# A change to a kernel

A Trainium2 kernel in raw Bass. Each change is traced through the code before it is run; then its result is given, and at the end why.

## The inputs

From the reference program:

~~~python
D_MODEL = 1024
BATCH = 1
SEQ = 256
DEPTH = 2
D_CONV = D_MODEL // 2
D_POOL = D_MODEL // 2
CONV_K = 31
POOL_WINDOWS = (2, 4, 8, 16)
N_POOL_GROUPS = len(POOL_WINDOWS)
POOL_GROUP = D_POOL // N_POOL_GROUPS
POOL_OUT_GROUP = D_MODEL // N_POOL_GROUPS
N_BRANCHES = 2
D_IN = 2 * D_CONV + D_POOL + N_BRANCHES * D_MODEL
N_EXPERT_GROUPS = 4
EXPERTS_PER_GROUP = 8
N_EXPERTS = N_EXPERT_GROUPS * EXPERTS_PER_GROUP
TOP_K = 2
D_EXPERT = D_MODEL // 4
N_MOD = 6
EPS = 1e-6
HEAD_DIM = 64
N_HEADS = D_MODEL // HEAD_DIM
SWA_Q_HEADS = N_HEADS // 2
SWA_KV_HEADS = max(1, SWA_Q_HEADS // 4)
MOBA_HEADS = N_HEADS - SWA_Q_HEADS
SWA_WIDTH = SWA_Q_HEADS * HEAD_DIM
SWA_KV_WIDTH = SWA_KV_HEADS * HEAD_DIM
MOBA_WIDTH = MOBA_HEADS * HEAD_DIM
MIX_WIDTH = SWA_WIDTH + MOBA_WIDTH
IN_COLS = SWA_WIDTH + 2 * SWA_KV_WIDTH + 3 * MOBA_WIDTH
SWA_WINDOW = 128
SWA_BLOCK = 128
MOBA_BLOCK = 256
MOBA_TOPK = 3
MOBA_Q_CHUNK = 128
T5_BUCKETS = 32
T5_MAX_DIST = 128
N_MOD_2 = 9
def setup_inputs(seed=0):
    out = dict(first_inputs(seed))
    for name, value in second_inputs(seed + 1).items():
        if name != "x":
            out[name + "_2"] = value
    return out
def setup_inputs(seed=0):
    import zlib
    import numpy as np
    out = dict(_drawn_inputs(seed))
    spreads = {}
    factors = {'conv_b': 4.547,
     'conv_ln_g': 3.743,
     'conv_ln_b': 7.085,
     'b_conv_out': 5.677,
     'b_router_group': 27.118,
     'b_router_expert': 6.597,
     'mix_b_in_2': 5.396,
     'attn_sinks_2': 4.4,
     'group_gain_2': 7.184,
     'ada_b_2': 2.836}
    for name, (base, spread) in spreads.items():
        noise = np.random.default_rng([zlib.crc32(name.encode()), seed]).standard_normal(out[name].shape)
        drawn = base * np.exp(spread * noise) if base else spread * noise
        out[name] = __import__('jax').numpy.asarray(drawn.astype(out[name].dtype))
    for name, factor in factors.items():
        out[name] = (out[name] * factor).astype(out[name].dtype)
    return out
~~~

## The kernel

This version passes the check below. Parts that the changes do not touch are left out, as marked.

~~~python
import math
from contextlib import ExitStack
import numpy as np
import concourse.bass as bass
from concourse import mybir
F32 = mybir.dt.float32
ALU = mybir.AluOpType
ACT = mybir.ActivationFunctionType
X = mybir.AxisListType.X
P = 128
T = 256
D = 1024
KD = D // P
TH = T // P
L = 2
EPS = 1e-6
DC = 512
KC = DC // P
TAPS = 31
# ... lines 20 to 22 left out
GRP = 4
EPG = 8
NE = GRP * EPG
# ... lines 26 to 33 left out
UNITS_FF = 2816 // 256
RING = 4
BUF = 3 * KD * 256
COLS = 768
AC = COLS // P
# ... lines 39 to 51 stand in the diff
ROWS_1 = dict(norm1=(0, 8), ada=(8, 48), conv_b=(56, 4), ln_g=(60, 4), ln_b=(64, 4), out_b=(68, 8),
              pool_s=(76, 8), norm2=(84, 8))
NR_1 = 92
ROWS_2 = dict(ada=(0, 72), pre=(72, 24), post=(96, 24))
NR_2 = 120
ROWS_3 = dict(q=(0, 4), k=(4, 1), qb=(5, 4), kb=(9, 4), gain=(13, 8))
NR_3 = 21
# ... lines 59 to 65 left out
def build(nc, a, out, scratch):
    with ExitStack() as ctx:
        def sb(name, shape):
            return ctx.enter_context(nc.sbuf_tensor(name, shape, F32))
        def sem(name):
            return ctx.enter_context(nc.semaphore(name))
# ... lines 72 to 79 left out
        acc = sb("acc", [P, 2, COLS])
# ... lines 81 to 83 left out
        ones = sb("ones", [P, P])
# ... lines 85 to 88 left out
        mod = sb("mod", [P, 72])
        gs = sb("gs", [P, KD])
        cvec = sb("cvec", [P, 2 * KD])
# ... lines 92 to 94 left out
        vbias = sb("vbias", [P, 640])
        sinks = sb("sinks", [P, SWA])
# ... lines 97 to 102 stand in the diff
        ps = ctx.enter_context(nc.psum_tensor("ps", [P, 8, 512], F32))
# ... lines 104 to 137 left out
        pr, at = carve(at, 4, 384)
# ... lines 139 to 145 stand in the diff
        arrived, all_in, layer_go = sem("arrived"), sem("all_in"), sem("layer_go")
        cleared = [sem(n) for n in NAMES] + [sem(n) for n in ("act_own", "dve_own", "pool_own", "pe_own")]
        S = Named(**{n: s for n, s in zip(NAMES, cleared)})
# ... lines 149 to 161 left out
        def turn(blk, l, unit):
# ... lines 163 to 168 stand in the diff
                eng.wait_ge(arrived, (n + 1) * 4)
                eng.sem_inc(all_in, 1)
                first, last = cleared[0].num, cleared[-1].num
                assert last - first == len(cleared) - 1
                eng.sem_clear(range(first, last + 1))
# ... lines 174 to 178 left out
        def wada(unit):
            return ring[:, unit % RING, :].rearrange("p (k n) -> p k n", k=KD)
# ... lines 181 to 184 left out
            return v[:, at:at + n]
# ... lines 186 to 204 stand in the diff
                for g, col in enumerate(groups):
                    cols = slice(col * 256, (col + 1) * 256)
                    last = g == len(groups) - 1
                    parts = ((0, KD),) if not last or len(groups) == 3 else (
                        ((0, 4), (4, 8)) if len(groups) == 2 else THIRDS)
# ... lines 210 to 226 stand in the diff
            sp.dma_start(stg[0:8, 0, :], a.c[0].rearrange("(k p) -> k p", p=P)).then_inc(first_in, 16)
            sp.dma_start(stg[8:16, 0, :], a.c_2[0].rearrange("(k p) -> k p", p=P)).then_inc(first_in, 16)
            sp.dma_start(stg[16:24, 0, :], a.final_norm_g.rearrange("(k p) -> k p", p=P)).then_inc(first_in, 16)
            sp.dma_start(xin, a.x[0].rearrange("(h p) d -> p h d", p=P)).then_inc(first_in, 16)
# ... lines 231 to 239 stand in the diff
                def rows(name, src):
                    at, n = ROWS_1[name]
# ... lines 242 to 257 left out
                sp.dma_start(rb[:, 0:GRP], a.b_router_group[lc, :].to_broadcast([P, GRP])).then_inc(small[0], 16)
                sp.dma_start(rb[:, GRP:NL], a.b_router_expert[lc, :].to_broadcast([P, NE])).then_inc(small[0], 16)
# ... lines 260 to 265 left out
                for half in range(2):
                    cols = slice(half * 512, half * 512 + 512)
                    send(BRANCH_1, wo[:, :, cols], kpn(a.w_conv_out[lc], cols, 0, KC))
                send(BRANCH_1, ring[:, BRANCH_1 % RING, 4 * D:5 * D].rearrange("p (g n) -> p g n", g=KC),
# ... lines 270 to 281 stand in the diff
                    sp.dma_start(dst, src).then_inc(small[1], 16)
# ... lines 283 to 305 left out
                for u in range(3):
                    group_unit(1, l, MIX_2[u], a.mix_w_in_2, [3 * u, 3 * u + 1, 3 * u + 2])
                group_unit(1, l, OUT_2[0], a.mix_w_out_2, [0, 1])
                group_unit(1, l, OUT_2[1], a.mix_w_out_2, [2])
# ... lines 310 to 318 stand in the diff
            sp.wait_ge(fin, 16)
        @block.tensor
        def _(pe):
            own = Own(pe, pe_own)
            mm = nc.tensor.matmul
# ... lines 324 to 329 left out
            def sum_squares(n, parts=1, bank=2):
                for k in range(KD):
                    pe.wait_ge(S.sq, 8 * n + k + 1)
                    half = k * parts // KD
                    per = KD // parts
# ... lines 335 to 344 stand in the diff
                pe.transpose(ps[:, 4, 0:n_a], stg[0:n_a, 0, :], ident[0:n_a, 0:n_a])
# ... lines 346 to 355 left out
            def down(unit, slot, n, out_at, first, final):
                w = wdown(unit)
                for d in range(KD):
                    bank, col, opens = out_at(d)
                    for c in range(2):
                        last = mm(ps[:, bank, col:col + n], w[:, c, d * P:(d + 1) * P],
                                  act[:, slot, c, 0:n], start=(first and c == 0 and opens),
                                  stop=(final and c == 1), skip_group_check=True)
# ... lines 364 to 375 stand in the diff
                        if need > 0:
# ... lines 377 to 384 left out
                def turn_act(e):
# ... lines 386 to 390 left out
                    for w in range(nw):
                        for c in range(2):
                            last = pe.transpose(ps[:, 2, (2 * w + c) * P:(2 * w + c + 1) * P],
# ... lines 394 to 400 stand in the diff
                    for w in range(nw):
                        for c in range(2):
                            for n in range(2):
                                last = mm(ps[:, 4 + 2 * w + n, :], actT[:, e % 2, w, c, :],
# ... lines 405 to 413 stand in the diff
                        for c in range(2):
# ... lines 415 to 420 left out
                for e in range(NE):
                    if e + 1 < NE:
                        up(e + 1, 0, KD // 2)
                    turn_act(e)
# ... lines 425 to 434 stand in the diff
            for k in range(KD):
# ... lines 436 to 439 left out
                                        ident[:])
# ... lines 441 to 467 stand in the diff
                    if g == 0:
# ... lines 469 to 486 left out
                                           lambda k: w3(unit)[:, g, k, c * P:(c + 1) * P], hk)
# ... lines 488 to 494 stand in the diff
                pe.wait_ge(S.ev, 12)
                wait_landed(pe, 0, l, BRANCH_1)
# ... lines 497 to 512 left out
                pe.wait_ge(S.lns, KC)
                for j in range(4):
                    pe.wait_ge(S.yb, 2 * j + 2)
                    for c in range(2):
                        at = (2 * j + c) * P
                        last = project(ps[:, j, c * T:(c + 1) * T], lambda k: wo[:, k, at:at + P],
# ... lines 519 to 525 stand in the diff
                    if j % 2 == 0:
# ... lines 527 to 529 left out
                                       lambda k: w3(unit)[:, j % 2, k, c * P:(c + 1) * P], lambda k: ga[:, k, :])
# ... lines 531 to 537 stand in the diff
                for k in range(KD):
# ... lines 539 to 556 left out
                mm(ps[:, 4, 2 * GRP:3 * GRP], ones[:], og[:, 1, :], start=False, stop=True).then_inc(S.rank, 1)
# ... lines 558 to 597 left out
            boundary(pe, own, L + 1)
            with pe.Fori(0, L) as l:
# ... lines 600 to 612 stand in the diff
                    for k in range(KD):
                        pe.wait_ge(S.h, 16 * f + k + 1)
# ... lines 615 to 647 stand in the diff
                        for c in range(2):
                            last = project(ps[:, bank, c * T:(c + 1) * T],
                                           lambda k: w3(unit)[:, g, k, c * P:(c + 1) * P], hk)
                        last.then_inc(S.mm, 1)
                    m0, m1, m2 = MIX_2
                    wait_landed(pe, 1, l, m0)
                    for b in range(2):
# ... lines 655 to 659 left out
                        last.then_inc(S.mm, 1)
                    project(ps[:, 2, 0:T], lambda k: w3(m0)[:, 2, k, 0:P], hk)
                    for hf in range(TH):
                        last = project(ps[:, 2, T + hf * P:T + (hf + 1) * P],
# ... lines 664 to 670 stand in the diff
                    pair(0, m1, 1, 0)
# ... lines 672 to 678 stand in the diff
                    for hf in range(TH):
                        evicted(S.qk, 4 + hf)
# ... lines 681 to 687 stand in the diff
                            return qa[r:r + HD, i % 4, :], ka[r:r + HD, 0, :], lambda b: va[:, b, r:r + HD]
# ... lines 689 to 693 left out
                    for i in range(NH + 3):
                        if i < NH:
# ... lines 696 to 699 left out
                            mm(ps[:, 4 + i % 2, T:384], q[:, 0:P], k[:, 0:P], start=True, stop=True).then_inc(S.S, 1)
# ... lines 701 to 710 left out
                        if t >= 0:
# ... lines 712 to 716 left out
                            bank = t // 2 % 2
# ... lines 718 to 723 left out
                    for c in range(KD):
# ... lines 725 to 727 left out
                        project(ps[:, 4 + c // 2, c % 2 * T:c % 2 * T + T],
                                lambda k: w3(unit)[:, g, k, c % 2 * P:c % 2 * P + P], lambda k: yT[:, k, :]
# ... lines 730 to 736 stand in the diff
# ... lines 737 to 742 left out
        def _(eng):
            own = Own(eng, act_own)
            act_ = nc.scalar.activation
            def squares(n, src, ready, first, each=1):
                for k in range(KD):
                    if ready is not None:
                        eng.wait_ge(ready, first + k * each)
                    act_(tA[:, k, :], src(k), ACT.Square).then_inc(S.sq, 1)
            def root(n, width=D, bank=2, cols=T):
                eng.wait_ge(S.sum, n + 1)
# ... lines 753 to 759 stand in the diff
            def xk(k):
                return x[:, k, :]
            def gate_silu(slot, banks, n, count):
                eng.wait_ge(S.gu, count)
                act_(silu[:, slot, :, 0:n], ps[:, banks:banks + 2, 0:n], ACT.Silu).then_inc(S.sil, 1)
# ... lines 765 to 773 left out
            def experts(nw):
# ... lines 775 to 780 left out
                for e in range(NE):
# ... lines 782 to 786 left out
                    if e % EPG == EPG - 1:
                        eng.wait_ge(S.down, e + 1)
# ... lines 789 to 793 left out
            act_(cvec[:], ps[:, 4, 0:16], ACT.Silu).then_inc(init_v, 1)
            eng.wait_ge(init_v, 1)
            act_(fvec[:], ps[:, 4, 16:24], ACT.Identity).then_inc(init_v, 1)
# ... lines 797 to 802 left out
            with eng.Fori(0, L) as l:
# ... lines 804 to 826 left out
                for c in range(KC):
                    eng.wait_ge(S.lnz, c + 1)
                    act_(cv[:, c, :], cv[:, c, :], ACT.Silu, bias=row(vA, ROWS_1, "ln_b", c),
                         scale=row(vA, ROWS_1, "ln_g", c)).then_inc(S.lns, 1)
# ... lines 831 to 856 left out
            with eng.Fori(0, L) as l:
# ... lines 858 to 860 left out
                for f in range(2):
# ... lines 862 to 865 left out
                    base = UNITS_FF * f
# ... lines 867 to 870 left out
                    eng.wait_ge(S.down, UNITS_FF * (f + 1))
# ... lines 872 to 881 left out
                    for n, (dst, c0, bank, name) in enumerate(tiles):
                        eng.wait_ge(S.mm, n + 1)
# ... lines 884 to 919 left out
        def _(eng):
            v_ = nc.vector
            own = Own(eng, dve_own)
            def ada_unit(blk, l, unit, n, slot, cond, extra=0):
                wait_landed(eng, blk, l, unit, extra)
# ... lines 925 to 943 stand in the diff
            def normalize(n, p, scale_at, gain):
                own.link(v_.scalar_tensor_tensor(gs[:], mod[:, scale_at:scale_at + KD], 1.0, gain, ALU.add, ALU.mult))
# ... lines 946 to 949 left out
            def product(slot, banks, n, count):
                eng.wait_ge(S.sil, count)
                if not isinstance(count, int) or count >= 3:
                    eng.wait_ge(S.down, count - 2)
                v_.tensor_tensor(act[:, slot, :, 0:n], silu[:, slot, :, 0:n], ps[:, banks:banks + 2, n:2 * n],
                                 ALU.mult).then_inc(S.act, 1)
            def copy_vectors(n_a, n_b):
                eng.wait_ge(S.vec_t, 1)
                own(v_.tensor_copy(vA[:, 0:n_a], ps[:, 4, 0:n_a]))
                own(v_.tensor_copy(vB[:, 0:n_b], ps[:, 4, 128:128 + n_b]))
                own.wait()
            v_.memset(ones[:], 1.0).then_inc(consts, 1)
# ... lines 962 to 964 left out
            eng.wait_ge(init_v, 2)
            for j in range(4):
                last = v_.tensor_copy(xf[:, j * 512:(j + 1) * 512], ps[:, j, :])
            last.then_inc(init_v, 1)
            eng.wait_ge(init_t, 3)
            v_.tensor_tensor(ga.rearrange("p k t -> p (k t)")[0:NH, 0:384], ps[0:NH, 5, 0:384],
# ... lines 971 to 976 stand in the diff
                               ).then_inc(bias_m, 1)
# ... lines 978 to 996 stand in the diff
                    v_.tensor_tensor(vpad[:, 2 * pair:2 * pair + 2, PAD:], sg[:, 2 * pair:2 * pair + 2, :],
                                     ps[:, 2 * pair, :].rearrange("p (c t) -> p c t", c=2), ALU.mult
# ... lines 999 to 1035 left out
                for c in range(KC):
                    v_.tensor_tensor(cv[:, c, :], cv[:, c, :], rstd[:, 0:T], ALU.mult).then_inc(S.lnz, 1)
                for j in range(KD):
                    eng.wait_ge(S.ya_t, j // 2 + 1)
# ... lines 1040 to 1046 stand in the diff
                                            mod[:, 16 + j:17 + j], x[:, j, :], ALU.mult, ALU.add
# ... lines 1048 to 1054 stand in the diff
                lg = rt[:, 0:72].rearrange("p (h n) -> p h n", h=TH)
# ... lines 1056 to 1058 left out
                m1, c1, m2, c2 = (rt[:, 98 + 2 * i:100 + 2 * i] for i in range(4))
# ... lines 1060 to 1067 left out
                slot = rt[:, 280:280 + 2 * WINDOWS_MAX].rearrange("p (w h) -> p w h", h=TH)
# ... lines 1069 to 1090 left out
                eng.sem_inc(S.sel, 1)
# ... lines 1092 to 1117 left out
                v_.tensor_tensor(d2, m2, m1, ALU.subtract).then_inc(S.log, 1)
# ... lines 1119 to 1131 left out
                def experts(nw):
                    eng.wait_ge(S.cs, 1)
                    own.link(v_.tensor_copy(cslot[:, 0:nw, :], ps[:, 4, 0:nw * NE].rearrange("p (w n) -> p w n", w=nw)))
                    def weigh(e):
# ... lines 1136 to 1138 left out
                        for w in range(nw):
                            last = v_.scalar_tensor_tensor(act[:, e % 2, w, :], silu[:, e % 2, w, :],
                                                           cslot[:, w, e:e + 1],
                                                           ps[:, e % 2 if nw == 1 else w, 256:512],
                                                           ALU.mult, ALU.mult)
                        last.then_inc(S.act, 1)
# ... lines 1145 to 1150 stand in the diff
                                eng.wait_ge(S.sc_t, 4 * g + p + 1)
                                if g:
                                    eng.wait_ge(S.xs, 4 * g + p - 3)
                                for c in range(2):
                                    k = 2 * p + c
                                    last = v_.scalar_tensor_tensor(x[:, k, :], ps[:, 3 - p % 2, c * T:(c + 1) * T],
                                                                   mod[:, 40 + k:41 + k], x[:, k, :],
                                                                   ALU.mult, ALU.add)
# ... lines 1159 to 1165 stand in the diff
                    experts(2)
# ... lines 1167 to 1176 left out
            with eng.Fori(0, L) as l:
                def mod2(n):
                    ada_mod(n, 0, 3)
                def post(n, j, factor, gate_at, ready=None):
# ... lines 1181 to 1184 left out
                    for k in range(KD):
# ... lines 1186 to 1200 stand in the diff
                        invert(5)
# ... lines 1202 to 1213 stand in the diff
# ... lines 1214 to 1221 left out
                    for hf in range(TH):
                        eng.wait_ge(S.mm, 8 + hf)
                        v_.tensor_tensor(vb[:, hf, :], ps[:, 3 * (1 - hf), :], vbias[:, P:], ALU.add
                                         ).then_inc(S.vv, 1)
                    for i in range(NH + 1):
                        if i < NH:
                            st = stat[:, i % 4, :]
                            bank = ps[:, 4 + i % 2, :]
# ... lines 1230 to 1232 left out
                            v_.scalar_tensor_tensor(sc[:, i % 4, T:384], bank[:, T:384], HD ** -0.5,
                                                    bias[:, i, P:T], ALU.mult, ALU.add).then_inc(S.sc, 1)
# ... lines 1235 to 1255 left out
                    for k in range(KD):
                        v_.scalar_tensor_tensor(yT[:, k, :], yT[:, k, :], row(vB, ROWS_3, "gain", k),
                                                rstd[:, k // 4 * T:k // 4 * T + T], ALU.mult, ALU.mult
                                                ).then_inc(S.yn, 1)
                    post(4, 1, 1.0, 40)
                boundary(eng, own, l + L + 2, clears=True)
        @block.gpsimd
        def _(eng):
# ... lines 1264 to 1282 left out
            with eng.Fori(0, L) as l:
# ... lines 1284 to 1303 left out
                for j in range(4):
                    eng.wait_ge(S.ya, 2 * j + 2)
                    g_.tensor_tensor(ga[:, 2 * j:2 * j + 2, :], ga[:, 2 * j:2 * j + 2, :], gb[:, 2 * j:2 * j + 2, :],
                                     ALU.add).then_inc(S.mix, 1)
                boundary(eng, own, l + 1)
            boundary(eng, own, L + 1)
            with eng.Fori(0, L) as l:
                for n in range(3):
                    for k in range(KD):
                        eng.wait_ge(S.post, KD * n + k + 1)
                        g_.tensor_tensor(x[:, k, :], x[:, k, :], h[:, k, :], ALU.add).then_inc(S.xp, 1)
# ... lines 1315 to 1347 left out
~~~

## The check

Each version is built for the chip and then run in the instruction-level simulator with its race detector on. The run must end, and the outputs must be finite and agree with the reference within bounds. A version can fail by a data race, a semaphore race, a deadlock, NaN or inf, wrong values, a read of memory that it has not written, or a refusal by the build. The simulator fills memory that was never written with NaN and refuses most reads of bytes that still belong to an earlier tile.

## Change 1, to the kernel above

~~~diff
--- before.py
+++ after.py
@@ -39,13 +39,18 @@
 ARENA = 10560
 WINDOWS_MAX = T // P
 SLOTS = GRP * P
-ADA_1 = [0, 1, 2, 4, 6, 8, 10, 12]
+AHEAD = 3
+ADA_1 = [None] * AHEAD + [4, 6, 8, 10, 12]
 WIN_1 = [3, 5, 7, 9, 11]
-BRANCH_1, OUT_1, EXPERT_1 = 13, [14, 15], 16
+BRANCH_1, OUT_1 = 13, [14, 15]
+EXPERT_1 = [16 + e for e in range(28)] + [45, 47, 49, 50]
+AHEAD_1 = [44, 46, 48]
 UNITS_1 = 48
-ADA_2 = [0, 1, 2, 3] + [6 + 2 * i for i in range(8)]
+ADA_2 = [None] * AHEAD + [3] + [6 + 2 * i for i in range(8)]
 FFN_2A = [4, 5] + [7 + 2 * i for i in range(8)] + [22]
-MIX_2, OUT_2, FFN_2B = [23, 24, 25], [26, 27, 28], 29
+MIX_2, OUT_2 = [23, 24, 25], [26, 27, 28]
+FFN_2B = [29 + e for e in range(8)] + [38, 40, 42]
+AHEAD_2 = [37, 39, 41]
 UNITS_2 = 40
 assert UNITS_1 % RING == 0 and UNITS_2 % RING == 0
 WIN_GROUPS = [[0, 2, 1], [3, 4, 5], [6, 7, 8], [9, 10, 11], [12, 13]]
@@ -97,6 +102,8 @@
         rt = sb("rt", [P, 664])
         iota = sb("iota", [P, SLOTS])
         before = sb("before", [P, P])
+        ahead = sb("ahead", [P, AHEAD * AC])
+        cnext = sb("cnext", [P, KD])
         most = ctx.enter_context(nc.sbuf_tensor("most", [1, 1], mybir.dt.int32))
         cslot = sb("cslot", [P, WINDOWS_MAX, NE])
         stat = sb("stat", [P, 4, 8])
@@ -139,7 +146,7 @@
         pt, at = carve(at, 2, 384)
         assert at <= ARENA
         landed = [sem(f"landed{i}") for i in range(RING)]
-        free = [sem(f"free{i}") for i in range(RING)]
+        free = [(sem(f"free{i}"), sem(f"free_low{i}")) for i in range(RING)]
         small = [sem("small1"), sem("small2")]
         first_in, consts, init_t, init_v, bias_w, bias_r, bias_m, out_s, out_e, fin = (
             sem(n) for n in "first_in consts init_t init_v bias_w bias_r bias_m out_s out_e fin".split())
@@ -163,6 +170,11 @@
             return l * ((UNITS_1, UNITS_2)[blk] // RING) + (0, L * UNITS_1 // RING)[blk] + unit // RING
         def wait_landed(eng, blk, l, unit, extra=0):
             eng.wait_ge(landed[unit % RING], (turn(blk, l, unit) + extra + 1) * 48)
+        def release(eng, unit, parts=(0, 1)):
+            for part in parts:
+                eng.sem_inc(free[unit % RING][part], 1)
+        def units_in(u):
+            return u - 1 if u >= AHEAD else 1
         def boundary(eng, own, n, clears=False):
             eng.drain().then_inc(arrived, 1)
             if clears:
@@ -186,19 +198,34 @@
         vA, vB = vec[:, 0, :], vec[:, 1, :]
         @block.sync
         def _(sp):
-            def acquire(blk, l, unit, extra=0):
-                sp.wait_ge(free[unit % RING], turn(blk, l, unit) + extra + 1)
+            def acquire(blk, l, unit, extra=0, parts=(0, 1)):
+                for part in parts:
+                    sp.wait_ge(free[unit % RING][part], turn(blk, l, unit) + extra + 1)
             def send(unit, dst, src):
                 sp.dma_start(dst, src).then_inc(landed[unit % RING], 16)
             def kpn(w, cols, k0=0, k1=KD):
                 return w[:, k0 * P:k1 * P, cols].rearrange("a (k p) n -> p (a k) n", p=P)
             THIRDS = ((0, 3), (3, 6), (6, 8))
+            def ada_columns(unit, w, l, cols):
+                for k0, k1 in THIRDS:
+                    send(unit, wada(unit)[:, k0:k1, :], kpn(w[bass.ds(l, 1)], cols, k0, k1))
             def ada_unit(blk, l, w, u, extra=0, col=None):
                 unit = (ADA_1, ADA_2)[blk][u]
                 acquire(blk, l, unit, extra)
-                cols = slice(u * COLS, (u + 1) * COLS) if col is None else bass.ds(col, COLS)
-                for k0, k1 in THIRDS:
-                    send(unit, wada(unit)[:, k0:k1, :], kpn(w[bass.ds(l, 1)], cols, k0, k1))
+                ada_columns(unit, w, l, slice(u * COLS, (u + 1) * COLS) if col is None else bass.ds(col, COLS))
+            def ahead_unit(blk, l, u):
+                unit = (AHEAD_1, AHEAD_2)[blk][u]
+                cols = slice(u * COLS, (u + 1) * COLS)
+                acquire(blk, l, unit)
+                with sp.If(l < L - 1):
+                    after = nc.s_assert_within(l + 1, 1, L - 1, skip_runtime_bounds_check_because=
+                                               "this way is taken only where l < L - 1")
+                    ada_columns(unit, (a.w_ada, a.ada_w_2)[blk], after, cols)
+                with sp.Else():
+                    if blk == 0:
+                        ada_columns(unit, a.ada_w_2, 0, cols)
+                    else:
+                        sp.sem_inc(landed[unit % RING], 48)
             def group_unit(blk, l, unit, w, groups):
                 acquire(blk, l, unit)
                 wl = w[bass.ds(l, 1)]
@@ -210,17 +237,19 @@
                     for k0, k1 in parts:
                         send(unit, w3(unit)[:, g, k0:k1, :], kpn(wl, cols, k0, k1))
             def expert_unit(blk, l, unit, e, extra=0):
-                acquire(blk, l, unit, extra)
+                acquire(blk, l, unit, extra, (0,))
                 for g, w in enumerate((a.w_expert_gate, a.w_expert_up)):
                     send(unit, w3(unit)[:, g], w[bass.ds(l, 1), bass.ds(e, 1)].rearrange(
                         "a b (k p) n -> p (a b k) n", p=P))
+                acquire(blk, l, unit, extra, (1,))
                 send(unit, wdown(unit), a.w_expert_down[bass.ds(l, 1), bass.ds(e, 1)].rearrange(
                     "a b (k p) n -> p (a b k) n", p=P))
             def ffn_unit(l, f, unit, e, extra=0):
-                acquire(1, l, unit, extra)
+                acquire(1, l, unit, extra, (0,))
                 for g, w in enumerate((a.ffn_w_gate_2, a.ffn_w_up_2)):
                     send(unit, w3(unit)[:, g], w[bass.ds(l, 1), f, :, bass.ds(e * 256, 256)].rearrange(
                         "a (k p) n -> p (a k) n", p=P))
+                acquire(1, l, unit, extra, (1,))
                 send(unit, wdown(unit), a.ffn_w_down_2[bass.ds(l, 1), f, bass.ds(e * 256, 256), :].rearrange(
                     "a (k p) n -> p (a k) n", p=P))
             xin = tA.rearrange("p k t -> p (k t)").rearrange("p (h d) -> p h d", h=TH)
@@ -231,9 +260,10 @@
             sp.dma_start(rt[0:BUCKETS, 0:NH], a.rel_bias_2).then_inc(first_in, 16)
             sp.dma_start(rt[0:BUCKETS, 16:16 + 384], a.bucket_onehot).then_inc(first_in, 16)
             sp.dma_start(gb.rearrange("p k t -> p (k t)")[0:NH, 0:384], a.mask).then_inc(first_in, 16)
+            for u in range(AHEAD):
+                acquire(0, 0, u)
+                ada_columns(u, a.w_ada, 0, slice(u * COLS, (u + 1) * COLS))
             with sp.Fori(0, L) as l:
-                for u in range(3):
-                    ada_unit(0, l, a.w_ada, u)
                 group_unit(0, l, WIN_1[0], a.w_in, WIN_GROUPS[0])
                 sp.wait_ge(layer_go, l + 1)
                 lc = bass.ds(l, 1)
@@ -270,12 +300,15 @@
                      a.pool_w[lc].rearrange("a g p n -> p (a g) n"))
                 for j in range(2):
                     group_unit(0, l, OUT_1[j], a.w_out, [2 * j, 2 * j + 1])
-                with sp.Fori(0, NE // RING) as i:
+                with sp.Fori(0, NE // RING - 1) as i:
                     for j in range(RING):
-                        expert_unit(0, l, EXPERT_1 + j, i * RING + j, i)
+                        expert_unit(0, l, EXPERT_1[j], i * RING + j, i)
+                for e in range(NE - RING, NE):
+                    if e - (NE - RING) < AHEAD:
+                        ahead_unit(0, l, e - (NE - RING))
+                    expert_unit(0, l, EXPERT_1[e], e)
             with sp.Fori(0, L) as l:
-                for u in range(4):
-                    ada_unit(1, l, a.ada_w_2, u)
+                ada_unit(1, l, a.ada_w_2, AHEAD)
                 sp.wait_ge(layer_go, l + L + 2)
                 lc = bass.ds(l, 1)
                 def put(dst, src):
@@ -310,9 +343,10 @@
                 group_unit(1, l, OUT_2[2], a.mix_w_out_2, [3])
                 with sp.Fori(0, 2) as i:
                     for j in range(4):
-                        ffn_unit(l, 1, FFN_2B + j, i * 4 + j, i)
+                        ffn_unit(l, 1, FFN_2B[j], i * 4 + j, i)
                 for e in range(8, UNITS_FF):
-                    ffn_unit(l, 1, FFN_2B + e, e)
+                    ahead_unit(1, l, e - 8)
+                    ffn_unit(l, 1, FFN_2B[e], e)
             sp.wait_ge(out_e, 4)
             otile = tA.rearrange("p k t -> p (k t)").rearrange("p (h d) -> p h d", h=TH)
             sp.dma_start(out[0].rearrange("(h p) d -> p h d", p=P), otile).then_inc(fin, 16)
@@ -335,10 +369,10 @@
                     last = mm(ps[:, bank, half * T:half * T + T], ones[:], tA[:, k, :],
                               start=(k % per == 0), stop=(k % per == per - 1))
                 last.then_inc(S.sum, 1)
-            def ada_sum(n, slot, bank):
+            def ada_sum(n, slot, bank, col=0):
                 pe.wait_ge(S.ada_acc, n + 1)
                 for c in range(AC):
-                    last = mm(ps[:, bank, c:c + 1], acc[:, slot, c * P:(c + 1) * P], ones[:, 0:1],
+                    last = mm(ps[:, bank, col + c:col + c + 1], acc[:, slot, c * P:(c + 1) * P], ones[:, 0:1],
                               start=True, stop=True)
                 last.then_inc(S.ada_sum, 1)
             def vectors(n_a, n_b):
@@ -364,12 +398,17 @@
                 last.then_inc(S.down, 1)
             def free_after(s, count, unit):
                 pe.wait_ge(s, count)
-                pe.sem_inc(free[unit % RING], 1)
+                release(pe, unit)
+            def free_behind(count, unit, following, first=False):
+                pe.wait_ge(S.down, count)
+                release(pe, unit, (0, 1) if first else (1,))
+                if following is not None:
+                    release(pe, following, (0,))
             def by_pairs(d):
                 return 4 + d // 2, d % 2 * T, d % 2 == 0
             def experts(l, nw):
                 def up(e, k0, k1):
-                    unit = EXPERT_1 + e
+                    unit = EXPERT_1[e]
                     if k0 == 0:
                         wait_landed(pe, 0, l, unit)
                         need = e - 1 if nw == 1 else e
@@ -394,7 +433,7 @@
                                                 act[:, e % 2, w, c * P:(c + 1) * P], ident[:])
                     last.then_inc(S.at_t, 1)
                 def down_slots(e):
-                    unit = EXPERT_1 + e
+                    unit = EXPERT_1[e]
                     pe.wait_ge(S.at, e + 1)
                     if e % EPG == 0 and e:
                         pe.wait_ge(S.yg, e // EPG)
@@ -405,9 +444,11 @@
                                           wdown(unit)[:, c, n * 512:(n + 1) * 512],
                                           start=(e % EPG == 0 and c == 0), stop=(e % EPG == EPG - 1 and c == 1))
                     last.then_inc(S.down, 1)
-                    free_after(S.down, e + 1, unit)
+                    free_behind(e + 1, unit, EXPERT_1[e + 1] if e + 1 < NE else None, e == 0)
                 def scatter(g):
                     pe.wait_ge(S.yg, g + 1)
+                    if g == GRP - 1:
+                        pe.wait_ge(S.ada_mod, units_in(7) + 1)
                     for p in range(4):
                         if 4 * g + p >= 2:
                             pe.wait_ge(S.xs, 4 * g + p - 1)
@@ -425,10 +466,13 @@
                     if e + 1 < NE:
                         up(e + 1, KD // 2, KD)
                     down_slots(e)
+                    u = e - (NE - AHEAD)
+                    if u >= 0:
+                        ada_sum(8 - AHEAD + u, (8 - AHEAD + u) % 2, 3, u * AC)
                     if e % EPG == EPG - 1:
                         scatter(e // EPG)
-            for b in free[:3]:
-                pe.sem_inc(b, 1)
+            for b in range(3):
+                release(pe, b)
             pe.wait_ge(first_in, 16 * 7)
             pe.wait_ge(consts, 4)
             pe.transpose(ps[:, 4, 0:24], stg[0:24, 0, :], ident[0:24, 0:24]).then_inc(init_t, 1)
@@ -441,27 +485,25 @@
             last.then_inc(init_t, 1)
             mm(ps[0:NH, 5, 0:384], rt[0:BUCKETS, 0:NH], rt[0:BUCKETS, 16:400], start=True, stop=True
                ).then_inc(init_t, 1)
+            pe.wait_ge(init_v, 4)
+            for u in range(AHEAD):
+                ada_sum(u, u % 2, 0, u * AC)
             pe.wait_ge(bias_r, 32)
-            pe.wait_ge(init_v, 4)
             for i in range(NH // 2):
                 if i >= 4:
                     pe.wait_ge(bias_m, i - 3)
                 mm(ps[:, 4 + i % 4, :], act[:].rearrange("p a b t -> p (a b t)")[:, 0:P],
                    ring[:, 3, i * 512:(i + 1) * 512], start=True, stop=True).then_inc(init_t, 1)
             pe.wait_ge(init_t, 3 + NH // 2)
-            pe.sem_inc(free[3], 1)
+            release(pe, 3)
             boundary(pe, own, 0)
             with pe.Fori(0, L) as l:
                 sum_squares(0, bank=6)
                 pe.wait_ge(small[0], (l + 1) * (16 * SMALL_1))
                 vectors(NR_1, TAPS * KC)
-                for u in range(3):
-                    if u:
-                        pe.wait_ge(S.ada_mod, u)
-                    ada_sum(u, u % 2, 5)
                 def ada_later(u):
-                    pe.wait_ge(S.ada_mod, u)
-                    ada_sum(u, u % 2, 5)
+                    pe.wait_ge(S.ada_mod, units_in(u - 1))
+                    ada_sum(u - AHEAD, (u - AHEAD) % 2, 5)
                 for i in range(14):
                     u, g = divmod(i, 3)
                     unit = WIN_1[u]
@@ -488,7 +530,7 @@
                     last.then_inc(S.proj, 1)
                     if g == 2 or i == 13:
                         pe.wait_ge(S.proj, i + 1)
-                        pe.sem_inc(free[unit % RING], 1)
+                        release(pe, unit)
                     if i in (8, 12):
                         ada_later(3 + (i == 12))
                 ada_later(5)
@@ -519,7 +561,7 @@
                                        lambda k: cv[:, k, :], KC)
                     last.then_inc(S.ya_t, 1)
                 pe.wait_ge(S.ya_t, 4)
-                pe.sem_inc(free[BRANCH_1 % RING], 1)
+                release(pe, BRANCH_1)
                 pe.wait_ge(S.mix, 4)
                 for j in range(4):
                     unit = OUT_1[j // 2]
@@ -531,7 +573,7 @@
                     last.then_inc(S.o_t, 1)
                     if j % 2:
                         pe.wait_ge(S.o_t, j + 1)
-                        pe.sem_inc(free[unit % RING], 1)
+                        release(pe, unit)
                 sum_squares(1, bank=6)
                 for u in (6, 7):
                     ada_later(u)
@@ -600,13 +642,9 @@
                 sum_squares(0)
                 pe.wait_ge(small[1], (l + 1) * (16 * SMALL_2))
                 vectors(NR_2, NR_3)
-                for u in range(4):
-                    if u:
-                        pe.wait_ge(S.ada_mod, u)
-                    ada_sum(u, u % 2, 3)
                 for f in range(2):
                     base = UNITS_FF * f
-                    units = FFN_2A if f == 0 else [FFN_2B + e for e in range(UNITS_FF)]
+                    units = FFN_2A if f == 0 else FFN_2B
                     step = 2 if f == 0 else 1
                     if f:
                         sum_squares(5)
@@ -615,33 +653,41 @@
                     def up(unit, extra=0):
                         wait_landed(pe, 1, l, unit, extra)
                         gate_up(unit, 0, T, hk)
-                    def dn(unit, slot, count, first=False, final=False):
+                    def dn(e, slot, count, first=False, final=False):
                         pe.wait_ge(S.act, count)
-                        down(unit, slot, T, by_pairs, first, final)
-                        free_after(S.down, count, unit)
+                        down(units[e], slot, T, by_pairs, first, final)
+                        free_behind(count, units[e], None if final else units[e + 1], first)
                     up(units[0])
                     pe.wait_ge(S.act, base + 1)
                     up(units[1])
-                    dn(units[0], base % 2, base + 1, first=True)
+                    dn(0, base % 2, base + 1, first=True)
+                    if f == 0:
+                        ada_sum(0, 0, 3)
                     with pe.Fori(0, 2) as i:
                         for j in range(4):
                             pe.wait_ge(S.act, i * 4 + base + j + 2)
                             up(units[2 + j], i * step)
-                            dn(units[1 + j], (base + 1 + j) % 2, i * 4 + base + j + 2)
+                            dn(1 + j, (base + 1 + j) % 2, i * 4 + base + j + 2)
                             if f == 0:
-                                pe.wait_ge(S.ada_mod, i * 4 + j + 4)
-                                ada_sum(i * 4 + j + 4, j % 2, 3)
+                                pe.wait_ge(S.ada_mod, i * 4 + j + units_in(3))
+                                ada_sum(i * 4 + j + 1, (j + 1) % 2, 3)
+                    if f:
+                        ada_sum(12 - AHEAD, (12 - AHEAD) % 2, 3, 0)
                     pe.wait_ge(S.act, base + 10)
                     up(units[10])
-                    dn(units[9], (base + 9) % 2, base + 10)
-                    dn(units[10], (base + 10) % 2, base + 11, final=True)
+                    dn(9, (base + 9) % 2, base + 10)
+                    if f:
+                        ada_sum(10, 0, 3, AC)
+                    dn(10, (base + 10) % 2, base + 11, final=True)
+                    if f:
+                        ada_sum(11, 1, 3, 2 * AC)
                     sum_squares(1 if f == 0 else 6)
                     if f:
                         continue
                     sum_squares(2)
                     for k in range(KD):
                         pe.wait_ge(S.h, KD + k + 1)
-                    pe.wait_ge(S.ada_mod, 12)
+                    pe.wait_ge(S.ada_mod, units_in(11))
                     def evicted(s, n):
                         pe.wait_ge(s, n)
                     def pair(bank, unit, g, c0):
@@ -664,7 +710,7 @@
                                        lambda k: h[:, k, hf * P:(hf + 1) * P], lambda k: w3(m0)[:, 2, k, P:2 * P])
                     last.then_inc(S.mm, 1)
                     pe.wait_ge(S.mm, 3)
-                    pe.sem_inc(free[m0 % RING], 1)
+                    release(pe, m0)
                     wait_landed(pe, 1, l, m1)
                     pair(3, m1, 0, 0)
                     evicted(S.qk, 1)
@@ -672,7 +718,7 @@
                     evicted(S.qk, 2)
                     pair(1, m1, 2, 0)
                     pe.wait_ge(S.mm, 6)
-                    pe.sem_inc(free[m1 % RING], 1)
+                    release(pe, m1)
                     wait_landed(pe, 1, l, m2)
                     evicted(S.vv, 1)
                     pair(2, m2, 0, 0)
@@ -681,7 +727,7 @@
                         project(ps[:, 3 * (1 - hf), :], lambda k: h[:, k, hf * P:(hf + 1) * P],
                                 lambda k: w3(m2)[:, 1:3, k, :]).then_inc(S.mm, 1)
                     pe.wait_ge(S.mm, 9)
-                    pe.sem_inc(free[m2 % RING], 1)
+                    release(pe, m2)
                     def head(i):
                         if i < SWA:
                             r = HD * (i // 4)
@@ -730,7 +776,7 @@
                                 ).then_inc(S.mm, 1)
                         if c in (3, 5, 7):
                             pe.wait_ge(S.mm, 9 + c + 1)
-                            pe.sem_inc(free[unit % RING], 1)
+                            release(pe, unit)
                     sum_squares(4)
                 boundary(pe, own, l + L + 2)
             for hf in range(TH):
@@ -753,7 +799,7 @@
                 act_(std[:, 0:cols], ps[:, bank, 0:cols], ACT.Sqrt, bias=eps[:, 0:1], scale=1.0 / width
                      ).then_inc(S.std, 1)
             def shift(p, at, mods):
-                eng.wait_ge(S.ada_mod, mods)
+                eng.wait_ge(S.ada_mod, units_in(mods - 1))
                 for k in range(KD):
                     eng.wait_ge(S.hn, KD * p + k + 1)
                     act_(h[:, k, :], h[:, k, :], ACT.Identity, bias=mod[:, at + k:at + k + 1]).then_inc(S.h, 1)
@@ -925,19 +971,25 @@
                 w = wada(unit)
                 if not isinstance(n, int) or n >= 2:
                     eng.wait_ge(S.ada_sum, n - 1)
-                last = v_.tensor_scalar(acc[:, slot, :], w[:, 0, :], cvec[:, cond:cond + 1], None, ALU.mult)
+                last = v_.tensor_scalar(acc[:, slot, :], w[:, 0, :], cond[:, 0:1], None, ALU.mult)
                 for k in range(1, KD):
                     last.then_inc(S.ada_part, 1)
                     eng.wait_ge(S.ada_part, n * (KD - 1) + k)
-                    last = v_.scalar_tensor_tensor(acc[:, slot, :], w[:, k, :], cvec[:, cond + k:cond + k + 1],
+                    last = v_.scalar_tensor_tensor(acc[:, slot, :], w[:, k, :], cond[:, k:k + 1],
                                                    acc[:, slot, :], ALU.mult, ALU.add)
                 last.then_inc(S.ada_acc, 1)
                 eng.wait_ge(S.ada_acc, n + 1)
-                eng.sem_inc(free[unit % RING], 1)
-            def ada_mod(n, bias_at, bank):
-                eng.wait_ge(S.ada_sum, n + 1)
-                v_.tensor_tensor(mod[:, bass.ds(n * AC, AC)], ps[:, bank, 0:AC], vA[:, bass.ds(n * AC + bias_at, AC)],
+                release(eng, unit)
+            def ada_mod(u, bias_at, bank):
+                eng.wait_ge(S.ada_sum, u - AHEAD + 1)
+                v_.tensor_tensor(mod[:, bass.ds(u * AC, AC)], ps[:, bank, 0:AC], vA[:, bass.ds(u * AC + bias_at, AC)],
                                  ALU.add).then_inc(S.ada_mod, 1)
+            def mod_ahead(bias_at):
+                n = AHEAD * AC
+                v_.tensor_tensor(mod[:, 0:n], ahead[:], vA[:, bias_at:bias_at + n], ALU.add).then_inc(S.ada_mod, 1)
+            def keep_ahead(n, bank):
+                eng.wait_ge(S.ada_sum, n)
+                v_.tensor_copy(ahead[:], ps[:, bank, 0:AHEAD * AC]).then_inc(S.ada_mod, 1)
             def invert(n, cols=T):
                 eng.wait_ge(S.std, n + 1)
                 v_.reciprocal(rstd[:, 0:cols], std[:, 0:cols]).then_inc(S.rstd, 1)
@@ -971,6 +1023,9 @@
                              gb.rearrange("p k t -> p (k t)")[0:NH, 0:384], ALU.add).then_inc(bias_w, 1)
             eng.wait_ge(bias_w, 1)
             eng.sem_inc(init_v, 1)
+            for u in range(AHEAD):
+                ada_unit(0, 0, u, u, u % 2, cvec)
+            keep_ahead(AHEAD, 0)
             for i in range(NH // 2):
                 eng.wait_ge(init_t, 4 + i)
                 v_.tensor_copy(bias[:, 2 * i:2 * i + 2, :], ps[:, 4 + i % 4, :].rearrange("p (c t) -> p c t", c=2)
@@ -978,19 +1033,18 @@
             boundary(eng, own, 0, clears=True)
             with eng.Fori(0, L) as l:
                 def ada1(u):
-                    ada_unit(0, l, ADA_1[u], u, u % 2, 0)
+                    ada_unit(0, l, ADA_1[u], u - AHEAD, (u - AHEAD) % 2, cvec)
                 def mod1(u):
                     ada_mod(u, ROWS_1["ada"][0], 5)
                 v_.memset(vpad[:, :, 0:PAD], 0.0)
-                ada1(0)
+                with eng.If(l < L - 1):
+                    v_.tensor_copy(cnext[:], cvec[:, 0:KD])
+                with eng.Else():
+                    v_.tensor_copy(cnext[:], cvec[:, KD:2 * KD])
+                copy_vectors(NR_1, TAPS * KC)
+                mod_ahead(ROWS_1["ada"][0])
                 invert(0)
-                copy_vectors(NR_1, TAPS * KC)
-                mod1(0)
-                ada1(1)
-                mod1(1)
-                ada1(2)
-                mod1(2)
-                eng.wait_ge(S.ada_mod, 3)
+                eng.wait_ge(S.ada_mod, units_in(2))
                 normalize(0, 0, 8, row(vA, ROWS_1, "norm1", 0, KD))
                 def glu(pair):
                     eng.wait_ge(S.ev, 1 + pair)
@@ -1040,7 +1094,7 @@
                     v_.scalar_tensor_tensor(ga[:, j, :], ps[:, j // 2, j % 2 * T:j % 2 * T + T],
                                             row(vA, ROWS_1, "out_b", j), ga[:, j, :], ALU.add, ALU.mult
                                             ).then_inc(S.ya, 1)
-                eng.wait_ge(S.ada_mod, 6)
+                eng.wait_ge(S.ada_mod, units_in(5))
                 for j in range(KD):
                     eng.wait_ge(S.o_t, j // 2 + 1)
                     v_.scalar_tensor_tensor(x[:, j, :], ps[:, j // 2, j % 2 * T:j % 2 * T + T],
@@ -1048,7 +1102,7 @@
                                             ).then_inc(S.xm, 1)
                 invert(1)
                 mod1(6)
-                eng.wait_ge(S.ada_mod, 7)
+                eng.wait_ge(S.ada_mod, units_in(6))
                 normalize(1, 1, 32, row(vA, ROWS_1, "norm2", 0, KD))
                 ada1(7)
                 mod1(7)
@@ -1145,6 +1199,12 @@
                     for e in range(NE + 1):
                         if e < NE:
                             weigh(e)
+                        u = e - (NE - RING)
+                        if 0 <= u < AHEAD:
+                            n = 8 - AHEAD + u
+                            ada_unit(0, l, AHEAD_1[u], n, n % 2, cnext)
+                        elif e == NE:
+                            keep_ahead(8, 3)
                         if e and e % EPG == 0:
                             g = e // EPG - 1
                             for p in range(4):
@@ -1159,7 +1219,7 @@
                                     if c == 0:
                                         own(last)
                                 last.then_inc(S.xs, 1)
-                eng.wait_ge(S.ada_mod, 8)
+                eng.wait_ge(S.ada_mod, units_in(7))
                 fullest = eng.value_load(most[0:1, 0:1], min_val=0, max_val=T)
                 before_moe = own.n
                 with eng.If(fullest > P):
@@ -1186,15 +1246,13 @@
                         v_.scalar_tensor_tensor(h[:, k, :], ps[:, 4 + k // 2, k % 2 * T:k % 2 * T + T],
                                                 gs[:, k:k + 1], rstd[:, 0:T], ALU.mult, ALU.mult
                                                 ).then_inc(S.post, 1)
-                ada_unit(1, l, ADA_2[0], 0, 0, KD)
+                c2 = cvec[:, KD:2 * KD]
+                copy_vectors(NR_2, NR_3)
+                mod_ahead(0)
                 invert(0)
-                copy_vectors(NR_2, NR_3)
-                mod2(0)
-                for u in range(1, 4):
-                    ada_unit(1, l, ADA_2[u], u, u % 2, KD)
-                    mod2(u)
-                eng.wait_ge(S.ada_mod, 3)
+                eng.wait_ge(S.ada_mod, units_in(2))
                 normalize(0, 0, 8, vA[:, 72:80])
+                ada_unit(1, l, ADA_2[AHEAD], 0, 0, c2)
                 for f in range(2):
                     base = UNITS_FF * f
                     if f:
@@ -1202,12 +1260,19 @@
                         normalize(5, 2, 56, vA[:, 88:96])
                     for e in range(base, base + 3):
                         product(e % 2, 0, T, e + 1)
-                    with eng.Fori(0, 2) as i:
-                        for j in range(4):
-                            if f == 0:
-                                ada_unit(1, l, ADA_2[4 + j], i * 4 + 4 + j, j % 2, KD, i * 2)
-                            product((base + 3 + j) % 2, 0, T, i * 4 + base + 4 + j)
-                            if f == 0:
+                        if e == 1:
+                            mod2(AHEAD)
+                    if f:
+                        for e in range(3, UNITS_FF):
+                            if e >= 8:
+                                ada_unit(1, l, AHEAD_2[e - 8], e + 1, (e + 1) % 2, cnext)
+                            product((base + e) % 2, 0, T, base + e + 1)
+                        keep_ahead(12, 3)
+                    else:
+                        with eng.Fori(0, 2) as i:
+                            for j in range(4):
+                                ada_unit(1, l, ADA_2[4 + j], i * 4 + 1 + j, (1 + j) % 2, c2, i * 2)
+                                product((3 + j) % 2, 0, T, i * 4 + 4 + j)
                                 mod2(i * 4 + 4 + j)
                     post(1 if f == 0 else 6, 2 * f, 0.5, 16 + 48 * f)
                     if f:
~~~

### Trace

**Step 1. The hunks in order.**
- Constants: AHEAD=3. Block 1 uses units 3..50, block 2 uses units 3..42. EXPERT_1 and FFN_2B become lists with gaps; AHEAD_1=[44,46,48], AHEAD_2=[37,39,41].
- New SBUF `ahead` [P,18] and `cnext` [P,8]. `free[i]` becomes a pair of semaphores. New `release` and `units_in`.
- Sync: `acquire` takes parts, new `ahead_unit`, experts and FFN acquire part 0 then part 1; units 0..2 are preloaded once.
- PE: `ada_sum` gets a column, new `free_behind`, and ahead sums go to bank 3 (bank 0 at the start).
- ACT: the count in `shift`.
- DVE: `ada_mod`, `mod_ahead`, `keep_ahead`, the `cnext` copy, ahead units in `experts` and in FFN f=1.

**Step 2. Do the turns continue across layers?** Block 1 spans 48 units (3..50), and 48..50 fall on the next layer's turns 0..2: layer 1, unit 48 gives 12+12=24, equal to block 2's base of 24. Block 2 spans 40 units, 3..42. The numbering closes.

**Step 3. The start.** PE waits `init_v` 4, then sums units 0..2 into bank 0, columns 0..17. DVE's reads of banks 0..3 precede the third `init_v` increment. `keep_ahead(3, 0)` waits for three sums, while the bias matmuls use banks 4..7. No overlap of banks. ACT writes `cvec` before `init_v` 2, which DVE has awaited. `boundary(eng, own, 0, clears=True)` then resets the counters after the drains.

**Step 4. `cnext`.** Layer 0 of block 1 copies the c half, layer 1 the c_2 half; block 2 keeps c_2. Both operands are SBUF fp32. `copy_vectors` ends in `own.wait()` behind the copy, with later reads many semaphore waits away. The values are right.

**Step 5. `ada_mod` counts.** `mod_ahead` gives 1 and units 3..7 give 2..6. `units_in(2)`=1, `units_in(5)`=4, `units_in(6)`=5, `units_in(7)`=6. In block 2, `units_in(11)`=10 after units 3..11. For f=0, PE waits for 2 before `ada_sum(1)`; DVE has done `mod_ahead` and `mod2(3)` by then, the latter after the product with e=1. All agree among the printed waits. Waits in the left-out lines cannot be examined.

**Step 6. Expert tail of block 1.** Sync sends 44, 45, 46, 47, 48, 49, 50. DVE at e=28, 29, 30 makes n=5, 6, 7, and PE sums them at e=29, 30, 31 into bank 3. The last earlier use of bank 3, scatter g=2, was read by DVE at e=24, before `ada_acc` 6. At e=32 `keep_ahead(8, 3)` brings `ada_mod` to 7, and `scatter(3)` waits for `units_in(7) + 1`=7. DVE n=7 needs `ada_sum` 6, which PE gives at e=29; `weigh(30)` needs `up(30)`, issued in that same trip. No cycle. PE uses `EXPERT_1[e]` statically, so the gaps are followed here.

**Step 7. Split release.** `free_behind(e+1, unit e, unit e+1)` waits on S.down, whose matmuls stand behind the up matmuls of e+1. The Trainium skill's page "TensorE: Matmul & The Clock Gate" says that MATMULs start and complete in program order, so gate and up of e+1 have been read. Each expert gets one increment per part.

**Step 8. FFN f=0 in the PE Fori.** FFN_2A is 4,5,7,9,...,21,22. At i=1, `up(units[2 + j], i * step)` with step 2 stands for 15+2j: unit 7+2j plus 8, the same slot, two turns later. The release names units[1+j] and units[2+j] also fall in the right slots. This one is sound.

**Step 9. FFN f=1 in the same Fori: does it follow the gaps in FFN_2B?** FFN_2B = 29..36, 38, 40, 42, and step is 1. Trips cover up for e=2..9.
- i=0: units[2..5] = 31, 32, 33, 34, correct.
- i=1, j=0,1: 31+4=35 and 32+4=36, which are e=6 and e=7, correct.
- i=1, j=2: `units[4]`=33 with extra 1 means unit 37, slot 1. The real e=8 is unit 38, slot 2. Unit 37 is AHEAD_2[0], ada columns.
- i=1, j=3: 34+4=38, slot 2, whereas e=9 lies in unit 40, slot 0.

Sync sends `ffn_unit(l, 1, FFN_2B[e], e)` statically for e=8..10, with `ahead_unit` before each. Thus PE multiplies by the wrong slots. Nothing printed corrects the index.

**Step 10. The semaphores this reaches.** At i=1, j=2, `dn(3, ...)` stands for e=7. It releases part 1 of slot 0 (unit 36, right) and then part 0 of `units[4]`, slot 1. DVE meanwhile runs `ada_unit(1, l, AHEAD_2[0], 9, 1, cnext)` for unit 37, also slot 1, and ends with `release(eng, unit)`, adding one to both parts of slot 1.

So `free[1][0]` has two increments after unit 33's. PE's needs `S.act` base+8, which DVE gives with the product e=7, just before its unit-37 work. Nothing orders PE's increment against DVE's. Sync's acquire of unit 41 part 0 needs exactly one more than its acquire of 37 did, and either increment meets it. The preceding wait, unit 40 part 1, is met by PE's increment just before the stray one, so it does not order the stray one either. That is a wait different increments can meet.

**Step 11. What follows.** Part 1 of slot 1 for unit 41 is given by DVE alone. Sync may then write unit 41 over slot 1 while PE, at j=3, reads `wdown(units[4])`, slot 1, for e=8: a data race, later than step 10's wait. PE's j=3 release gives part 1 to slot 1 again, not slot 2. Unit 42 needs part 1 of slot 2 after unit 38, and nobody gives it: dn(9) releases slot 0 part 1 and slot 2 part 0. `up(units[10])` waits for unit 42's 48, which cannot be complete. A run that continued would hang in layer 0 of block 2.

**Step 12. Other places.** The last layer's `sem_inc(landed, 48)` leaves old FFN weights in the slots, finite and written. They feed only an unused `ahead`. DVE's unrolled f=1 loop uses n=9,10,11 after n=0..8, so its counts are contiguous.

**Step 13. Weighing.** The fault is the PE Fori indexing a list that is no longer regular. In order of occurrence it gives the ambiguous free count on slot 1 (race detector), then the overwrite of slot 1, then the certain hang at unit 42. The hang is certain if nothing stops the run sooner, but the unordered increments exist on every schedule and their wait comes first. The forecast is a semaphore race, with a data race or deadlock as the alternatives.

Verdict before the run: it fails with a semaphore race (chance of passing: 3 in 100).

### Result

The version failed with a semaphore race.

~~~text
SemaphoreRace: SP (I-1086) waits for semaphore $106 free1 >= 35, which can be met by DVE (I-8253) (incremented it to 35) and also by PE (I-5331) (incremented it to 36): on hardware the wait may pass after either.
~~~

## Trying a fix

Steps 9 and 10 found it: the I-1086 wait of SP on `free1` >= 35 is the part 0 acquire of unit 41, met by DVE I-8253 (35, unit 37) or stray PE I-5331 (36). PE needs static `FFN_2B` indices for f=1.

~~~diff
--- before.py
+++ after.py
@@ -664,14 +664,18 @@
                     if f == 0:
                         ada_sum(0, 0, 3)
-                    with pe.Fori(0, 2) as i:
-                        for j in range(4):
-                            pe.wait_ge(S.act, i * 4 + base + j + 2)
-                            up(units[2 + j], i * step)
-                            dn(1 + j, (base + 1 + j) % 2, i * 4 + base + j + 2)
-                            if f == 0:
+                    if f:
+                        for e in range(1, 9):
+                            pe.wait_ge(S.act, base + e + 1)
+                            up(units[e + 1])
+                            dn(e, (base + e) % 2, base + e + 1)
+                        ada_sum(12 - AHEAD, (12 - AHEAD) % 2, 3, 0)
+                    else:
+                        with pe.Fori(0, 2) as i:
+                            for j in range(4):
+                                pe.wait_ge(S.act, i * 4 + base + j + 2)
+                                up(units[2 + j], i * step)
+                                dn(1 + j, (base + 1 + j) % 2, i * 4 + base + j + 2)
                                 pe.wait_ge(S.ada_mod, i * 4 + j + units_in(3))
                                 ada_sum(i * 4 + j + 1, (j + 1) % 2, 3)
-                    if f:
-                        ada_sum(12 - AHEAD, (12 - AHEAD) % 2, 3, 0)
                     pe.wait_ge(S.act, base + 10)
                     up(units[10])
~~~

PE now reads units 38 and 40 for e=8 and e=9 and releases slots 2 and 0, so DVE alone frees units 37, 39 and 41. Unit 42 gets part 0 after `dn(7)` and part 1 after `dn(8)`. The sums 9, 10 and 11 follow the order of DVE without a cycle. The risk left is the tail of block 2 and its second layer; counts there close on paper, so a pass is likely. Chance of passing: 84 in 100.

The patched version passed the check.

The run confirms the repair in the simulator; the patched version was not run on a chip. It cures the fault: PE reads each unit and releases the slot that SP filled. The interleaved ahead units stay, no order beyond the change's own is added, and only the rolled PE loop for `f` = 1 is given up. The pass also covers the tail of block 2 and its second layer. The printed lines show no other place to mend.

## Why change 1 failed

A rolled loop that adds one turn per trip moves each unit by `RING`, so its list must rise by exactly 4 over four entries. Before the change `FFN_2B + e` did so, and the same loop was right. The gaps after e=7 break it.

The message shows one wait that either of two unordered increments can meet. An increment that could meet a wait for at least a count in place of one that the wait counts is harmless only if it is ordered after the wait or after the increments that the wait counts; PE's stray one is ordered after neither. The arithmetic comes from the code.

A chip would be harmed too (not run): PE reads ada columns as FFN weights, and part 1 of slot 2 is never released for unit 42, so SP and PE hang.

The trace in hindsight. The forecast was right, and steps 9 and 10 decided it.

One sentence is false, and it does not bear on the verdict. Step 2 puts units 48 to 50 on the next layer's turns 0..2, but they stand for its units 0 to 2, all of the same turn (12 in layer 0's count).

Step 5 left waits in omitted lines open, and the verdict did not rest on them. Step 11's overwrite of slot 1 and hang at unit 42 were not reached by the failing run. The patched version has neither: PE no longer reads slot 1 for e=8, and `dn(8, ...)` releases part 1 of unit 38, which the acquire of unit 42 waits for.

To carry over. When a change turns a consecutive unit list into one with gaps, recompute every rolled loop that indexes it as base entry plus a fixed step per trip, for both the slot it reads and the slot it releases.
